# A change to a kernel

A Trainium2 kernel in raw Bass. Each change is traced through the code before it is run; then its result is given, and at the end why.

## The inputs

From the reference program:

~~~python
D_MODEL = 1024
BATCH = 1
SEQ = 512
DEPTH = 2
DEC_BATCH = 1
DEC_SEQ = 32
PAST_LEN = 256
CHUNK = 64
Q_BLOCK = 128
HEAD_DIM = 64
N_DIFF_HEADS = D_MODEL // 256
N_SB_HEADS = D_MODEL // 128
N_FOX_HEADS = D_MODEL // HEAD_DIM
DIFF_W = N_DIFF_HEADS * 2 * HEAD_DIM
SB_W = N_SB_HEADS * HEAD_DIM
FOX_W = N_FOX_HEADS * HEAD_DIM
ROPE_DIM = HEAD_DIM // 4
ROPE_THETA = 500000.0
N_EXPERTS = 16
N_GROUPS = 4
EXPERTS_PER_GROUP = N_EXPERTS // N_GROUPS
TOP_K = 2
D_EXPERT = D_MODEL // 2
N_EVEN = (DEPTH + 1) // 2
N_ODD = DEPTH // 2
FORGET_BIAS_INIT = 3.0
EPS = 1e-6
kernel_name = 'hybrid_stream_diff_sb_fox_moe_step'
_drawn_inputs = setup_inputs
def setup_inputs(seed: int = 0) -> dict:
    key = jax.random.key(seed)
    ks = iter(jax.random.split(key, 40))
    def nrm(shape, scale=1.0):
        return jax.random.normal(next(ks), shape, jnp.float32) * scale
    D = D_MODEL
    return {
        'x_prompt': nrm((BATCH, SEQ, D)),
        'x_sample': nrm((DEC_BATCH, DEC_SEQ, D)),
        'c_prompt': nrm((BATCH, D)),
        'c_sample': nrm((DEC_BATCH, D)),
        'cache_diff_k': nrm((N_EVEN, DEC_BATCH, PAST_LEN, N_DIFF_HEADS, 2 * HEAD_DIM)),
        'cache_diff_v': nrm((N_EVEN, DEC_BATCH, PAST_LEN, N_DIFF_HEADS, 2 * HEAD_DIM)),
        'cache_sb_k': nrm((N_EVEN, DEC_BATCH, PAST_LEN, N_SB_HEADS, HEAD_DIM)),
        'cache_sb_v': nrm((N_EVEN, DEC_BATCH, PAST_LEN, N_SB_HEADS, HEAD_DIM)),
        'cache_fox_k': nrm((N_ODD, DEC_BATCH, PAST_LEN, N_FOX_HEADS, HEAD_DIM)),
        'cache_fox_v': nrm((N_ODD, DEC_BATCH, PAST_LEN, N_FOX_HEADS, HEAD_DIM)),
        'cache_fox_logf': jax.nn.log_sigmoid(FORGET_BIAS_INIT + nrm((N_ODD, DEC_BATCH, PAST_LEN, N_FOX_HEADS))),
        'w_ada': nrm((DEPTH, D, 6 * D), 0.5 * D ** -0.5),
        'b_ada': nrm((DEPTH, 6 * D), 0.02),
        'norm_mix': 1.0 + nrm((DEPTH, D), 0.02),
        'norm_ffn': 1.0 + nrm((DEPTH, D), 0.02),
        'w_in_even': nrm((N_EVEN, D, 3 * DIFF_W + 3 * SB_W), D ** -0.5),
        'w_out_even': nrm((N_EVEN, DIFF_W + SB_W, D), (DIFF_W + SB_W) ** -0.5),
        'diff_lq1': nrm((N_EVEN, HEAD_DIM), 0.1),
        'diff_lk1': nrm((N_EVEN, HEAD_DIM), 0.1),
        'diff_lq2': nrm((N_EVEN, HEAD_DIM), 0.1),
        'diff_lk2': nrm((N_EVEN, HEAD_DIM), 0.1),
        'diff_subln': 1.0 + nrm((N_EVEN, 2 * HEAD_DIM), 0.02),
        'w_in_odd': nrm((N_ODD, D, 3 * FOX_W + N_FOX_HEADS), D ** -0.5),
        'b_forget': FORGET_BIAS_INIT + nrm((N_ODD, N_FOX_HEADS), 0.1),
        'w_out_odd': nrm((N_ODD, FOX_W, D), FOX_W ** -0.5),
        'w_router': nrm((D, N_EXPERTS), D ** -0.5),
        'b_router': nrm((N_EXPERTS,), 0.01),
        'w_gate': nrm((DEPTH, N_EXPERTS, D, D_EXPERT), D ** -0.5),
        'w_up': nrm((DEPTH, N_EXPERTS, D, D_EXPERT), D ** -0.5),
        'w_down': nrm((DEPTH, N_EXPERTS, D_EXPERT, D), D_EXPERT ** -0.5),
        'norm_final': 1.0 + nrm((D,), 0.02),
    }
def setup_inputs(seed=0):
    import zlib
    import numpy as np
    out = dict(_drawn_inputs(seed))
    spreads = {}
    factors = {}
    for name, (base, spread) in spreads.items():
        noise = np.random.default_rng([zlib.crc32(name.encode()), seed]).standard_normal(out[name].shape)
        drawn = base * np.exp(spread * noise) if base else spread * noise
        out[name] = __import__('jax').numpy.asarray(drawn.astype(out[name].dtype))
    for name, factor in factors.items():
        out[name] = (out[name] * factor).astype(out[name].dtype)
    return out
~~~

## The kernel

This version passes the check below. Parts that the changes do not touch are left out, as marked.

~~~python
from contextlib import ExitStack
import numpy as np
import concourse.bass as bass
from concourse import mybir
F32 = mybir.dt.float32
F32R = mybir.dt.float32r
BF16 = mybir.dt.bfloat16
I32 = mybir.dt.int32
ALU = mybir.AluOpType
ACT = mybir.ActivationFunctionType
X = mybir.AxisListType.X
P = 128
D = 1024
KD = D // P
# ... lines 15 to 19 left out
N_DIFF, N_SB, N_FOX = D // 256, D // 128, D // HD
QKV = 3 * D
CB = 512
NE, NG, EPG = 16, 4, 4
DE = D // 2
KE = DE // P
EPS = 1e-6
NEG = -1e30
LAM_INIT = 0.8 - 0.6
# ... lines 29 to 38 left out
    def __init__(self, eng, sem, base=0):
        self.eng, self.sem, self.base, self.n = eng, sem, base, 0
# ... lines 41 to 48 left out
def encoder_step(nc, a, out, rope_dram):
    ctx = ExitStack()
    with ctx:
        def sb(name, shape, dt=F32):
            return ctx.enter_context(nc.sbuf_tensor(name, shape, dt))
        def sems(prefix, *names):
            return {n: ctx.enter_context(nc.semaphore(f"{prefix}_{n}")) for n in names}
# ... lines 56 to 61 left out
        def r32(ap):
            return bass.AP(tensor=rounded[ap.tensor.name], offset=ap.offset, ap=ap.ap)
# ... lines 64 to 70 left out
        arena = sb_both("arena", [P, TILES * QKV])
        ring = sb_both("ring", [P, 3, KD * CB])
# ... lines 73 to 99 left out
        lam = sb("lam", [P, 8])
# ... lines 101 to 103 left out
        wf = sb_both("wf", [P, 2, 256])
# ... lines 105 to 116 left out
        gates = sb("gates", [P, 2, TILES])
        bank = [ctx.enter_context(nc.psum_tensor(f"bank{i}", [P, 512], F32)) for i in range(8)]
# ... lines 119 to 125 stand in the diff
            phase_no[name] += 1
            eng.drain()
            eng.sem_inc(g["phase"], 1)
            eng.wait_ge(g["phase"], 4 * phase_no[name])
        def settle(eng):
            eng.sem_inc(g["settled"], 1)
        block = ctx.enter_context(nc.Block())
# ... lines 133 to 139 stand in the diff
            PH[n] = 4 * (i + 1)
        def setup_pool(pool):
# ... lines 142 to 154 left out
            pool.memset(silu_c[:, :, :], 0.0).then_inc(g["const"], 1)
            pool.wait_ge(g["const"], 1)
# ... lines 157 to 200 left out
        def rest_sync(sp):
            rest = [
                (wr[:, :, :], a["w_router"].rearrange("(k p) e -> p k e", p=P)),
                (br[:, :], a["b_router"].partition_broadcast(P)),
                (wf[:, 1, 0:P].rearrange("p (k e) -> p k e", e=N_FOX), a["w_in_odd"][0, :, QKV:QKV + N_FOX].rearrange("(k p) e -> p k e", p=P)),
                (bf_t[:, :], a["b_forget"].rearrange("a h -> h a")),
            ]
            for dst, src in rest:
                sp.dma_start(dst, src).then_inc(g["load_rest"], 16)
            sp.dma_start(rope[:, 0:NT, :, :].rearrange("p t a b -> p t (a b)"),
                         rope_dram[0:SEQ, :].rearrange("(t p) c -> p t c", p=P)).then_inc(g["load_rope"], 16)
            sp.dma_start(rope[0:DEC, NT, :, :].rearrange("p a b -> p (a b)"),
                         rope_dram[SEQ:TOK, :]).then_inc(g["load_rope"], 16)
            sp.dma_start(logf[:, 4:6, :], a["cache_fox_logf"][0, 0].rearrange("(t p) h -> p t h", p=P)).then_inc(g["load_rope"], 16)
        AD = sems("ada", "w0", "w1", "bias", "mv", "row", "spread", "shift", "stored", "mix", "ffn", "out")
# ... lines 216 to 227 left out
        def ada_store_before(sp, l, c, b):
            sp.wait_ge(AD["row"], c)
            sp.dma_start(mod_rows[l, :, bass.ds((b - 1) * CB, CB)], ada_row[:, :]).then_inc(AD["stored"], 16)
# ... lines 231 to 234 left out
        def ada_matvec(pe, c, acc):
            for h in range(2):
# ... lines 237 to 239 left out
                last.then_inc(AD["mv"], 1)
# ... lines 241 to 245 left out
        def ada_add(dve, c, acc):
            dve.wait_ge(AD["mv"], 2 * c + 2)
            dve.wait_ge(AD["bias"], 16 * c + 16)
            ada_rows(dve, ada_row, acc).then_inc(AD["row"], 1)
        def mod_load(sp, l, v, dst, sem):
# ... lines 251 to 274 stand in the diff
            norm_load(sp, l)
        def norm_load(sp, l):
            sp.dma_start(normg, a["norm_mix"][l, :].partition_broadcast(P)).then_inc(AD["mix"], 16)
        def out_load(sp, l):
# ... lines 279 to 281 left out
            sp.dma_start(normg, a["norm_ffn"][l, :].partition_broadcast(P)).then_inc(AD["ffn"], 16)
            mod_load(sp, l, 5, bc[:, G2], "ffn")
        def ada_pe(pe):
            pe.sem_inc(AD["w0"], 48)
            pe.sem_inc(AD["w1"], 48)
            for c in range(4):
# ... lines 288 to 301 stand in the diff
            pe.wait_ge(AD["row"], c + 1)
            if c >= 2:
                pe.wait_ge(AD["shift"], 2 * c - 2)
            for grp in range(2):
# ... lines 306 to 308 left out
                nc.tensor.matmul(spread_bank(c, grp)[0:n, :], ident[0:2, grp:grp + 1].to_broadcast([2, n]), pre_row[:, CB * c:CB * c + CB],
                                 start=True, stop=True).then_inc(AD["spread"], 1)
        def ada_act(act):
            act.preload_act_table_set("natural_log_exp_and_others")
            act.wait_ge(g["load_x"], 32)
            for j in range(TILES):
                row_rstd(act, 0, j)
            for c in range(2):
                for grp in range(2):
# ... lines 318 to 326 stand in the diff
                    n = (P, DEC)[grp]
                    dve.wait_ge(AD["spread"], 2 * c + grp + 1)
                    cc = slice(CB * (c - 2), CB * (c - 1))
                    ins = dve.scalar_tensor_tensor(out=mod1[0:n, 1, grp, cc], in0=spread_bank(c, grp)[0:n, :], scalar=1.0,
# ... lines 331 to 346 stand in the diff
        NORM_NO = {"norm_mix0": 0, "norm_ffn0": 1, "norm_mix1": 2, "norm_ffn1": 3}
# ... lines 348 to 354 left out
        def row_rstd(act, o, j, summed=None):
            s, t = NORM, TILE_ORDER[j]
# ... lines 357 to 364 left out
            act.activation(z, ss[0:r, t:t + 1], ACT.Ln, scale=1.0 / D, bias=eps[0:r, :]).then_inc(s["self"], 1)
# ... lines 366 to 406 left out
                dve.tensor_copy(sample_T[:, 4 * half:4 * half + 4, :], row_turned(0, half)).then_inc(s["smp"], 1)
        def row_pool(pool, l):
            s, o = NORM, 2 * l
            for flat in (hT_flat, hT2_flat):
                pool.tensor_copy(r32(flat[:, KD * TOK:HT_LEN]), ones[:, 0:P - DEC])
            for j in (0, 2, 4):
                t = TILE_ORDER[j]
                r = rows(t)
                pool.wait_ge(s["scaled"], TILES * o + j + 1)
                pool.tensor_tensor(h_rows[0:r, t, :], h_rows[0:r, t, :], scale_shift(f"norm_mix{l}", t)[1],
                                   ALU.add).then_inc(s["shifted"], 1)
# ... lines 418 to 465 left out
        NB, BW = 8, 3 * P
        UNITS = NB * TILES
        DIFF_UNITS = N_DIFF * TILES
        SAMPLE = SEQ
        FU = sems("fu", "raw0", "raw1", "hi", "lo", "mm", "smp", "ev_a", "ev_v", "ev_s")
# ... lines 471 to 479 left out
        def fuse_load(sp, l, b):
            g_b = NB * l + b
            if b >= 1:
                sp.wait_ge(FU["lo"], 4 * g_b)
                sp.wait_ge(FU["smp"], g_b)
            if l == 1:
                w = a["w_in_odd"][0][:, 0:QKV].rearrange("(k p) (s c) -> p k s c", p=P, s=3)
                c0 = P * b
            else:
                w = a["w_in_even"][0][:, 3 * CB * (b // N_DIFF):3 * CB * (b // N_DIFF + 1)].rearrange("(k p) (s c) -> p k s c", p=P, s=3)
                c0 = P * (b % N_DIFF)
            for h in range(2):
                dst = fu_raw[:, 4 * BW * h:4 * BW * (h + 1)].rearrange("p (k s c) -> p k s c", k=4, s=3)
                for k in range(4):
                    sp.dma_start(dst[:, k, :, :], w[:, 4 * h + k, :, c0:c0 + P]).then_inc(FU[f"raw{h}"], 16)
# ... lines 495 to 501 left out
        def fuse_low(dve, l, b, q):
            dve.wait_ge(FU["hi"], 4 * (NB * l + b) + q + 1)
            c = slice(2 * BW * q, 2 * BW * (q + 1))
            dve.tensor_tensor(r32(fu_lo[b % 2][:, c]), fu_raw[:, c], f32(fu_hi[b % 2][:, c]), ALU.subtract).then_inc(FU["lo"], 1)
        def fuse_product(pe, l, n, k0, k1):
# ... lines 507 to 514 left out
            hi, lo = r32(by_row(fu_hi[b % 2])), r32(by_row(fu_lo[b % 2]))
# ... lines 516 to 588 left out
        F0 = sems("f0", "past0", "past1", "lam", "rope_self", "roped", "tr", "tr_ev", "o_ev")
        DF = sems("df", "s", "m", "e", "self_v", "w", "pt", "pt_ev", "pv", "sq", "ss", "self_a", "rs", "normed")
        SB = sems("sb", "z", "self_a", "e", "sp", "r", "tri", "w", "pv")
# ... lines 592 to 636 left out
        def even_pool(pool):
            heads = lambda n: a["cache_" + n][0, 0].rearrange("(t p) h d -> p t (h d)", p=P)
            def past(i):
# ... lines 640 to 646 left out
                pool.dma_start(f0_pk[i % 2], heads(n + "_k")[:, :, c0:c0 + P]).then_inc(F0[f"past{i % 2}"], 16)
                pool.dma_start(f0_pv[i % 2], heads(n + "_v")[:, :, c0:c0 + P]).then_inc(F0[f"past{i % 2}"], 16)
            def store(b):
                prompt_rows_out(pool, b)
                sample_rows_out(pool, b)
                if b < N_DIFF:
                    pool.wait_ge(F0["roped"], 2 * b + 2)
# ... lines 654 to 661 left out
            def running(v):
                m, t = v // TILES, v % TILES
                s, j = f0_p[v % 2], NT - 1 - t
                pool.wait_ge(SB["sp"], 2 * v + 2)
                if t == 0 and m >= 1:
                    pool.wait_ge(SB["tri"], 2 * (v - 1))
                pool.tensor_copy(sb_r[:, :, P * j:P * j + P], s[:, :, 0:P]).then_inc(SB["r"], 1)
                if t >= 1:
# ... lines 670 to 677 stand in the diff
            for i in range(NB):
                store(i)
                if 1 <= i < NB - 1:
                    past(i + 1)
# ... lines 682 to 688 stand in the diff
                    pe.wait_ge(DF["pt_ev"], u + 1)
                else:
                    pe.wait_ge(SB["w"], 2 * (u - DIFF_UNITS) + 2)
            def turn_q_k(i):
                if i >= 1:
                    unit_free(TILES * i - 2)
                if i < N_DIFF:
                    pe.wait_ge(F0["roped"], 2 * i + 1)
                else:
                    prompt_rows_out(pe, i)
                for n in range(2):
                    transpose_to(fx_bank(TILES * i, n), [(fu_rows[i % 2][:, t, P * n:P * n + P], P) for t in range(NT)],
                                 P).then_inc(F0["tr"], 1)
            def turn_rest(i):
                if i < N_DIFF:
                    pe.wait_ge(F0["roped"], 2 * i + 2)
                else:
                    sample_rows_out(pe, i)
                pe.wait_ge(F0[f"past{i % 2}"], 32 * (i // 2) + 32)
# ... lines 708 to 751 left out
            def diff_values(u):
# ... lines 753 to 766 left out
                last.then_inc(DF["pv"], 1)
            def sb_logits(u):
# ... lines 769 to 774 left out
                for h in range(2):
# ... lines 776 to 782 stand in the diff
                        nc.tensor.matmul(fx_bank(u, h)[:, DEC * n:DEC * n + DEC], f0_kT[half, P * (6 - n):P * (7 - n)],
                                         f0_qT[half, SEQ:TOK], start=n == 0, stop=False, skip_group_check=True)
                for h in range(2):
                    nc.tensor.matmul(fx_bank(u, h)[:, 0:DEC], ident_b[:, :], strict_b[:, 0:DEC], start=False, stop=True,
                                     skip_group_check=True).then_inc(SB["z"], 1)
            def sb_later(u):
                v, t = u - DIFF_UNITS, u % TILES
                m, j = v // TILES, NT - 1 - t
                n = SEQ - P * j if t < NT else 3 * DEC
                for h in range(2):
                    b, s = fx_bank(u, h), f0_p[v % 2][:, h, :]
                    pe.wait_ge(SB["sp"], 2 * v + h + 1)
# ... lines 795 to 802 left out
                    elif t >= 1:
                        pe.wait_ge(SB["r"], 5 * m + SB_R[t - 1])
# ... lines 805 to 836 left out
            def norm_sum(m):
                pe.wait_ge(DF["sq"], m + 1)
                if m < N_DIFF:
                    pe.wait_ge(F0["tr_ev"], 3 * (m + N_DIFF) + 3)
# ... lines 841 to 850 left out
            for u in range(UNITS):
                i, t = u // TILES, u % TILES
                n = u + TILES + 1
                if t == NT:
# ... lines 855 to 860 left out
                    else:
                        out_product(pe, 0, 0, 0, OUT_KS[0][2:6])
# ... lines 863 to 869 stand in the diff
                else:
# ... lines 871 to 886 left out
                    elif t == 0:
                        norm_sum(i - N_DIFF)
                    elif t == 1 and i == NB - 1:
                        norm_sum(N_DIFF)
                    elif t == 2:
# ... lines 892 to 894 left out
                            pe.wait_ge(AD["row"], ada_chunk(i, 0) + 1)
# ... lines 896 to 902 stand in the diff
                r, n = rows(t), nkeys(t)
                if u >= 2:
                    act.wait_ge(DF["pt"], u - 1)
                for c in range(2):
                    o = 8 * (u % 2) + c
                    act.wait_ge(DF["m"], 2 * u + c + 1)
                    act.activation(f0_p[u % 2][0:r, c, 0:n], fx_bank(u, c)[0:r, 0:n], ACT.Exp, scale=1.0,
                                   bias=small[0:r, o:o + 1], accum_out=small[0:r, o + 2:o + 3]).then_inc(DF["e"], 1)
            def diff_turned(u):
# ... lines 912 to 914 left out
                if u >= 1:
                    act.wait_ge(DF["pv"], u)
                if t < NT:
                    act.activation(f0_pt[0][:, 0:r * n], fx_bank(u, 0)[:, 0:r * n], ACT.Copy).then_inc(DF["pt_ev"], 1)
                else:
                    act.activation(f0_pt[0][:, 0:2 * r], fx_bank(u, 0)[:, 0:2 * r], ACT.Copy)
                    act.activation(f0_pt[0][0:DEC, 2 * r:3 * r], fx_bank(u, 0)[0:DEC, 2 * r:3 * r],
                                   ACT.Copy).then_inc(DF["pt_ev"], 1)
# ... lines 923 to 965 left out
            def q_out(i):
                act.wait_ge(F0["tr"], 3 * i + 1)
                if i >= 1:
                    scores_done(i)
                act.activation(f0_qT[:, 0:SEQ], fx_bank(TILES * i, 0)[:, :], ACT.Copy, scale=HD ** -0.5).then_inc(F0["tr_ev"], 1)
            def late_out(i):
                act.wait_ge(F0["tr"], 3 * i + 3)
                act.activation(f0_kT[:, SEQ:SEQ + PAST + DEC], bank[7][:, 0:PAST + DEC], ACT.Copy)
                act.activation(f0_qT[:, SEQ:TOK], bank[7][:, PAST + DEC:PAST + 2 * DEC], ACT.Copy,
                               scale=HD ** -0.5).then_inc(F0["tr_ev"], 1)
            def norm_square(m):
                if m < N_DIFF:
                    act.wait_ge(F0["o_ev"], 2 * m + 1)
                    if m >= 1:
                        act.wait_ge(DF["normed"], m)
                    act.activation(df_sq, mixT[:, m, 0:SEQ], ACT.Square).then_inc(DF["sq"], 1)
                else:
                    act.wait_ge(F0["o_ev"], 2 * N_DIFF)
                    act.activation(df_sq_s.rearrange("p (h c) -> p h c", c=DEC), mixT[:, 0:N_DIFF, SEQ:TOK], ACT.Square).then_inc(DF["sq"], 1)
            def norm_scale(m):
                z, n = (df_sq, SEQ) if m < N_DIFF else (df_sq_s, P)
                act.wait_ge(DF["ss"], m + 1)
                act.activation(z, bank[7][:, 0:n], ACT.Ln, scale=1.0 / P, bias=eps[:, :]).then_inc(DF["self_a"], 1)
# ... lines 989 to 995 stand in the diff
            row_high(act, 0, 1)
# ... lines 997 to 1001 left out
            fuse_rows_act(act, 0, 2)
# ... lines 1003 to 1008 stand in the diff
                i, t = u // TILES, u % TILES
# ... lines 1010 to 1014 left out
                if t < NT:
# ... lines 1016 to 1023 left out
                    elif t == 1:
                        norm_scale(i - N_DIFF)
                    elif t == 2 and i == NB - 1:
# ... lines 1027 to 1030 left out
                else:
                    if i + 1 < NB:
                        q_out(i + 1)
                    second(u)
                    if i + 1 < NB:
# ... lines 1036 to 1042 stand in the diff
                r, n = rows(t), nkeys(t)
                for c in range(2):
# ... lines 1045 to 1047 left out
            def diff_weights(u):
# ... lines 1049 to 1053 left out
                dve.tensor_scalar(small[0:r, o + 5:o + 6], small[0:r, o + 5:o + 6], lam[0:r, 2:3], None, ALU.mult)
# ... lines 1055 to 1057 left out
            def sb_soft(u):
                v, t = u - DIFF_UNITS, u % TILES
                n = P * (t + 1) if t < NT else 3 * DEC
                for h in range(2):
                    s = f0_p[v % 2][:, h, 0:n]
                    dve.wait_ge(SB["e"], 2 * v + h + 1)
                    dve.scalar_tensor_tensor(out=s, in0=fx_bank(u, h)[:, 0:n], scalar=0.0, in1=s, op0=ALU.max,
                                             op1=ALU.add).then_inc(SB["sp"], 1)
# ... lines 1066 to 1090 left out
            def k_out(i):
                dve.wait_ge(F0["tr"], 3 * i + 2)
                if i >= 1:
                    if i - 1 < N_DIFF:
                        dve.wait_ge(DF["s"], 2 * TILES * i)
                    else:
                        dve.wait_ge(SB["z"], 2 * TILES * (i - N_DIFF))
                dve.tensor_copy(f0_kT[:, 0:SEQ], fx_bank(TILES * i, 1)[:, :]).then_inc(F0["tr_ev"], 1)
            def mixed(i, late):
                u = TILES * i + (TILES if late else NT)
                if i < N_DIFF:
                    dve.wait_ge(DF["pv"], u)
                else:
                    dve.wait_ge(SB["pv"], u - DIFF_UNITS)
                if late:
                    dve.tensor_copy(mixT[:, i, SEQ:TOK], bank[6][:, 0:DEC]).then_inc(F0["o_ev"], 1)
                else:
                    dve.tensor_copy(mixT[:, i, 0:SEQ], bank[6][:, :]).then_inc(F0["o_ev"], 1)
            def norm_apply(m):
# ... lines 1110 to 1114 left out
                dve.scalar_tensor_tensor(out=o, in0=o, scalar=subg[:, :], in1=z, op0=ALU.mult, op1=ALU.mult).then_inc(DF["normed"], 1)
            lk = Link(dve, DF["self_v"])
            rl = Link(dve, F0["rope_self"])
# ... lines 1118 to 1128 stand in the diff
            row_shift(dve, 0, 3)
            row_low(dve, 0, 1)
            row_scale(dve, 0, 4)
            row_low(dve, 0, 2)
            row_low(dve, 0, 3)
            fuse_rows_dve(dve, 0, 1)
# ... lines 1135 to 1144 stand in the diff
                i, t = u // TILES, u % TILES
                fuse_rows_dve(dve, 0, u + TILES)
# ... lines 1147 to 1150 left out
                if t < NT:
                    if is_diff(u + 1):
                        diff_maxima(u + 1)
                    if i + 2 < NB:
                        fuse_low(dve, 0, i + 2, t)
# ... lines 1156 to 1162 left out
                    elif t == 3 and i == NB - 1:
# ... lines 1164 to 1167 left out
                else:
# ... lines 1169 to 1172 left out
                    if i + 1 < NB:
                        k_out(i + 1)
# ... lines 1175 to 1181 stand in the diff
        FG_DVE = {"biased": 1, "logf": 2, "second": 3, "rest": 4, "first": 5}
        FX = sems("fx", "past0", "past1", "tr", "tr_ev", "s", "m", "e", "p", "pt", "pt_ev", "pv", "o_ev", "self_v")
# ... lines 1184 to 1195 left out
        def fox_sync(sp):
            ck = a["cache_fox_k"][0, 0].rearrange("(t p) h d -> p t (h d)", p=P)
            cv = a["cache_fox_v"][0, 0].rearrange("(t p) h d -> p t (h d)", p=P)
            def past(i):
                if i >= 2:
                    sp.wait_ge(FX["tr"], 3 * (i - 2) + 3)
                    sp.wait_ge(FX["pv"], TILES * (i - 1))
# ... lines 1203 to 1215 left out
            sp.wait_ge(NORM["shift_v"], 6)
# ... lines 1217 to 1222 left out
            for i in range(NB):
                store(i)
                if i + 2 < NB:
                    fuse_load(sp, 1, i + 2)
# ... lines 1227 to 1235 left out
            ada_store_before(sp, 1, 24, 12)
        def fox_pool(pool):
# ... lines 1238 to 1244 stand in the diff
                for k in range(KD):
                    w_hi, w_lo = (r32(wf[:, i, N_FOX * k:N_FOX * k + P]) for i in range(2))
                    for acc, c0, c1 in ((bank[7], 0, SEQ), (bank[6], SEQ, TOK)):
                        r_hi, r_lo = r32(hT[:, k, c0:c1]), r32(hT2[:, k, c0:c1])
                        last = split_product(acc[:, 0:c1 - c0], w_hi, w_lo, r_hi, r_lo, k == 0, k == KD - 1)
                last.then_inc(FG["pe"], 1)
                pe.wait_ge(g["load_rope"], 48)
# ... lines 1252 to 1333 left out
            for u in range(UNITS):
                i, t = u // TILES, u % TILES
                n = u + TILES + 1
                if t == NT:
# ... lines 1338 to 1343 left out
                    else:
                        out_product(pe, 1, 0, 0, OUT_KS[1][4:6])
# ... lines 1346 to 1352 stand in the diff
                else:
                    scores(u + 1)
# ... lines 1355 to 1364 left out
                    if i == NB - 1 and t == NT - 1:
                        out_product(pe, 1, 0, 0, OUT_KS[1][0:4])
                    values(u)
                    if t == 1:
# ... lines 1369 to 1375 stand in the diff
                r, n = rows(t), nkeys(t)
                if u >= 2:
                    act.wait_ge(FX["pt"], 2 * (u - 2) + 2)
                for h in range(2):
                    c = 4 * (u % 2) + h
                    act.wait_ge(FX["m"], 2 * u + h + 1)
                    act.activation(fx_p[u % 2][h][0:r, 0:n], fx_bank(u, h)[0:r, 0:n], ACT.Exp, scale=1.0,
                                   bias=small[0:r, c:c + 1], accum_out=small[0:r, c + 2:c + 3]).then_inc(FX["e"], 1)
            def turned(u):
                t = u % TILES
                r, n = rows(t), len(key_tiles(t))
                if u >= 1:
                    act.wait_ge(FX["pv"], u)
                for h in range(2):
                    act.wait_ge(FX["pt"], 2 * u + h + 1)
                    if t < NT:
                        act.activation(fx_pt[h][:, 0:r * n], fx_bank(u, h)[:, 0:r * n], ACT.Copy).then_inc(FX["pt_ev"], 1)
                    else:
                        act.activation(fx_pt[h][:, 0:2 * r], fx_bank(u, h)[:, 0:2 * r], ACT.Copy)
                        act.activation(fx_pt[h][0:DEC, 2 * r:3 * r], fx_bank(u, h)[0:DEC, 2 * r:3 * r],
                                       ACT.Copy).then_inc(FX["pt_ev"], 1)
# ... lines 1397 to 1435 left out
            act.activation(d3_b[64:64 + N_FOX, :], fg_res, ACT.Copy).then_inc(FG["act"], 1)
            act.wait_ge(FG["pe"], FG_PE["turned"])
            act.activation(logf[:, 0:NT, :], bank[4][:, 0:NT * N_FOX].rearrange("p (t h) -> p t h", h=N_FOX), ACT.Copy)
            act.activation(logf[0:DEC, 6, :], bank[4][0:DEC, NT * N_FOX:TILES * N_FOX], ACT.Copy).then_inc(FG["act"], 1)
            for u in range(UNITS):
# ... lines 1441 to 1454 left out
                else:
                    if i + 1 < NB:
                        q_out(i + 1)
# ... lines 1458 to 1464 stand in the diff
                r, n = rows(t), nkeys(t)
# ... lines 1466 to 1469 left out
            def normed(u):
# ... lines 1471 to 1484 left out
            def mixed(i, late):
                dve.wait_ge(FX["pv"], TILES * i + (TILES if late else NT))
                if late:
                    dve.tensor_copy(mixT[:, i, SEQ:TOK], bank[6][:, 0:DEC]).then_inc(FX["o_ev"], 1)
                else:
                    dve.tensor_copy(mixT[:, i, 0:SEQ], bank[6][:, :]).then_inc(FX["o_ev"], 1)
# ... lines 1491 to 1516 left out
            dve.wait_ge(g["load_rest"], 64)
# ... lines 1518 to 1521 left out
            fuse_low(dve, 1, 1, 2)
            fuse_low(dve, 1, 1, 3)
            fuse_rows_dve(dve, 1, 3)
            dve.wait_ge(FG["act"], FG_ACT["log"])
            dve.scalar_tensor_tensor(out=fg_logf, in0=fg_y, scalar=0.0, in1=fg_e, op0=ALU.min, op1=ALU.subtract).then_inc(FG["dve"], 1)
            dve.wait_ge(FG["dve"], FG_DVE["logf"])
            lk.do(dve.tensor_copy(fg_late[:, PAST:PAST + DEC], fg_logf[:, SEQ:TOK]))
            dve.tensor_tensor_scan(fg_cum[:, 0:SEQ], ones[0:N_FOX, 0:1].to_broadcast([N_FOX, SEQ]), fg_logf[:, 0:SEQ], 0.0,
# ... lines 1530 to 1536 stand in the diff
            dve.wait_ge(FG["dve"], FG_DVE["second"])
            dve.tensor_tensor(fg_res, fg_res, d2_b[0:N_FOX, :], ALU.subtract).then_inc(FG["dve"], 1)
# ... lines 1539 to 1541 left out
            for u in range(UNITS):
                i, t = u // TILES, u % TILES
                fuse_rows_dve(dve, 1, u + TILES)
                if t == 0:
                    if i >= 1:
                        mixed(i - 1, True)
                    normed(u)
                if t < NT:
                    maxima(u + 1)
                    if i + 2 < NB:
                        fuse_low(dve, 1, i + 2, t)
                    if t == 3:
                        ada_add(dve, i + 16, bank[7])
                    normed(u + 1)
# ... lines 1556 to 1558 left out
                else:
                    mixed(i, False)
                    if i + 1 < NB:
# ... lines 1562 to 1568 stand in the diff
        OUT_TILES = (0, NT, 1, 2, 3)
        OUT_POOL = (0, 1, 2)
        W0, MIX, W1 = ([(c, q) for q in range(4)] for c in ("w0", "mix", "w1"))
        OUT_PIECES = (W0 + [MIX[2], MIX[0], MIX[1], MIX[3]] + W1, W0 + MIX + W1)
        def out_piece(piece):
# ... lines 1574 to 1577 left out
            n, cc = (0 if c == "w0" else 1), slice(2 * CB * q, 2 * CB * (q + 1))
            return out_hi[n][:, cc], ring[:, 1 - n, cc], ring[:, 1 - n, cc]
        def out_split(l, *pieces):
            return 12 * l + max(OUT_PIECES[l].index(v) for v in pieces) + 1
        def out_load_block(sp, l, n):
            sp.wait_ge(FU["mm"], NT * NB * (l + 1))
            sp.dma_start(ring[:, 1 - n, :].rearrange("p (k c) -> p k c", k=KD),
                         a["w_out_even" if l == 0 else "w_out_odd"][0][:, CB * n:CB * n + CB].rearrange("(k p) c -> p k c", p=P)
                         ).then_inc(OUT[f"w{n}"], 16)
        def out_high(act, l, i):
            c, q = OUT_PIECES[l][i]
# ... lines 1589 to 1596 stand in the diff
        def out_low(dve, l, i):
# ... lines 1598 to 1603 stand in the diff
            if j >= 2:
                pe.wait_ge(OUT["ev"], 10 * l + 2 * (j - 2) + n + 1)
            for k in ks:
# ... lines 1607 to 1617 stand in the diff
                eng.wait_ge(out_sems[f"kv{l}_{n}"], 16 * 2 * NB)
        def out_pe(pe, l):
            s, o = NORM, 2 * l + 1
            name = f"norm_ffn{l}"
            def turn(j):
# ... lines 1623 to 1631 left out
                for half in range(2):
                    for k in range(4):
# ... lines 1634 to 1641 stand in the diff
                    out_product(pe, l, j, 0, OUT_KS[l])
                    router_logits(pe, name, j - 2)
                out_product(pe, l, j, 1, OUT_KS[l])
# ... lines 1645 to 1648 left out
            phase_end("pe", pe)
        def out_act(act, l):
            s, o = NORM, 2 * l + 1
            act.preload_act_table_set("natural_log_exp_and_others")
            act.activation(r32(hT2_flat[:, KD * TOK:HT_LEN]), ones[:, 0:P - DEC], ACT.Copy)
            for i in range(7, 12):
                out_high(act, l, i)
            def evacuate(j):
                act.wait_ge(s["tr"], 10 * o + 2 * j + 1)
                act.activation(hT[:, 0:4, cols(OUT_TILES[j])], turned(j, 0), ACT.Copy).then_inc(s["ev_a"], 1)
            for j, t in enumerate(OUT_TILES):
                r = rows(t)
                z = rstd[0:r, t:t + 1]
                act.wait_ge(OUT["add"], 5 * l + j + 1)
# ... lines 1663 to 1696 left out
                dve.tensor_tensor(x[0:r, t, :], x[0:r, t, :], tmp[0:r, :], ALU.add).then_inc(OUT["add"], 1)
# ... lines 1698 to 1989 left out
        def moe_pe(pe, l):
# ... lines 1991 to 2005 left out
            def gate_or_up(c, n):
# ... lines 2007 to 2013 left out
                hi, lo = (r32(v[c].rearrange("p (k c) -> p k c", k=KD)) for v in (m_high, m_low))
# ... lines 2015 to 2027 left out
            def down_before(n, last_down=False):
                pe.wait_ge(s["al"], n)
                hi, lo = (r32(v[slab_of("d", last_down)].rearrange("p (k c) -> p k c", k=KE)) for v in (m_high, m_low))
# ... lines 2031 to 2212 left out
        def final_dve(dve):
            dve.wait_ge(AD["mix"], 96 + 16)
            combine(dve, 1, 0)
            for j, t in enumerate(TILE_ORDER):
# ... lines 2217 to 2219 left out
                dve.wait_ge(NORM["rstd"], 4 * TILES + j + 1)
                dve.scalar_tensor_tensor(out=h_rows[0:r, t, :], in0=x[0:r, t, :], scalar=rstd[0:r, t:t + 1],
                                         in1=nf[0:r, :], op0=ALU.mult, op1=ALU.mult).then_inc(NORM["scaled"], 1)
            phase_end("dve", dve)
        def final_sync(sp):
            for j, t in enumerate(TILE_ORDER):
                sp.wait_ge(NORM["scaled"], 4 * TILES + j + 1)
# ... lines 2227 to 2232 left out
        def _(sp):
            setup_sync(sp)
            ada_sync(sp)
            for l in range(2):
                if l == 0:
# ... lines 2238 to 2244 stand in the diff
            final_sync(sp)
        @block.tensor
        def _(pe):
            phase_end("pe", pe)
# ... lines 2249 to 2282 left out
                moe_dve(dve, l)
            final_dve(dve)
# ... lines 2285 to 2291 stand in the diff
                else:
# ... lines 2293 to 2296 left out
            phase_end("pool", pool)
_INS = ["x_prompt", "x_sample", "c_prompt", "c_sample", "cache_diff_k", "cache_diff_v", "cache_sb_k", "cache_sb_v",
        "cache_fox_k", "cache_fox_v", "cache_fox_logf", "w_ada", "b_ada", "norm_mix", "norm_ffn", "w_in_even",
# ... lines 2300 to 2333 left out
~~~

## The check

Each version is built for the chip and then run in the instruction-level simulator with its race detector on. The run must end, and the outputs must be finite and agree with the reference within bounds. A version can fail by a data race, a semaphore race, a deadlock, NaN or inf, wrong values, a read of memory that it has not written, or a refusal by the build. The simulator fills memory that was never written with NaN and refuses most reads of bytes that still belong to an earlier tile.

## Change 1, to the kernel above

~~~diff
--- before.py
+++ after.py
@@ -119,7 +119,7 @@
         hT = hT_flat[:, 0:KD * TOK].rearrange("p (k c) -> p k c", k=KD)
         hT2_flat = work[:, 0:HT_LEN]
         hT2 = hT2_flat[:, 0:KD * TOK].rearrange("p (k c) -> p k c", k=KD)
-        g = sems("g", "settled", "phase", "const", "load_x", "load_small", "load_rest", "load_rope", "pre_w", "setup")
+        g = sems("g", "settled", "phase", "const", "load_x", "load_small", "load_rest", "load_rope", "pre_w2", "pre_w3", "wf", "setup")
         out_sems = sems("out", "kv0_0", "kv0_1", "kv1_0", "kv1_1", "y")
         phase_no = {"pe": 0, "act": 0, "dve": 0, "pool": 0}
         def phase_end(name, eng):
@@ -133,7 +133,6 @@
         PH = {}
         order = ["setup"]
         for l in range(2):
-            order += ([f"ada{l}"] if l == 0 else []) + ["even" if l == 0 else "fox"]
             order += [f"out{l}", f"route{l}", f"moe{l}"]
         order += ["final"]
         for i, n in enumerate(order):
@@ -251,24 +250,19 @@
             for grp in range(2):
                 n = (P, DEC)[grp]
                 sp.dma_start(dst[0:n, grp, :], mod_rows[l, grp, D * v:D * v + D].partition_broadcast(n)).then_inc(AD[sem], 16)
-        pre_w = [ring[:, c % 3, :].rearrange("p (k c) -> p k c", k=KD) for c in range(4)]
+        pre_w = [v.rearrange("p (k c) -> p k c", k=KD) for v in (ring[:, 0, :], ring[:, 1, :], ring[:, 2, :], arena[:, 5120:9216])]
         pre_row = arena[0:2, 0:4 * CB]
         def ada_sync(sp):
-            for c in range(4):
-                if c == 3:
-                    sp.wait_ge(AD["mv"], 2)
-                sp.dma_start(pre_w[c], a["w_ada"][0, :, CB * c:CB * c + CB].rearrange("(p k) c -> p k c", k=KD)
-                             ).then_inc(AD[f"w{c % 2}"] if c < 2 else g["pre_w"], 16)
+            sp.dma_start(pre_row, a["b_ada"][0, 0:4 * CB].partition_broadcast(2)).then_inc(AD["bias"], 64)
+            for c, sem in enumerate((AD["w0"], AD["w1"], g["pre_w2"], g["pre_w3"])):
+                sp.dma_start(pre_w[c], a["w_ada"][0, :, CB * c:CB * c + CB].rearrange("(p k) c -> p k c", k=KD)).then_inc(sem, 16)
                 if c == 1:
                     sp.dma_start(x[:, 0:NT, :], a["x_prompt"][0].rearrange("(t p) d -> p t d", p=P)).then_inc(g["load_x"], 16)
                     sp.dma_start(x[0:DEC, NT, :], a["x_sample"][0]).then_inc(g["load_x"], 16)
-                if c == 2:
-                    sp.dma_start(pre_row, a["b_ada"][0, 0:4 * CB].partition_broadcast(2)).then_inc(AD["bias"], 64)
-                    norm_load(sp, 0)
-                    rest_sync(sp)
-                    sp.wait_ge(g["pre_w"], 16)
+            norm_load(sp, 0)
+            fuse_load(sp, 0, 0)
+            rest_sync(sp)
             sp.sem_inc(AD["stored"], 64)
-            fuse_load(sp, 0, 0)
         def mix_load(sp, l):
             mod_load(sp, l, 0, mod1[:, 0], "mix")
             mod_load(sp, l, 1, mod1[:, 1], "mix")
@@ -288,14 +282,13 @@
                 if c < 2:
                     pe.wait_ge(AD[f"w{c}"], 64)
                 else:
-                    pe.wait_ge(g["pre_w"], 16 * (c - 1))
+                    pe.wait_ge(g[f"pre_w{c}"], 16)
                 for k in range(KD):
                     last = ada_products(bank[c], pre_w[c][:, k, :], k, k == 0, k == KD - 1)
                 last.then_inc(AD["mv"], 2)
                 if c >= 1:
                     ada_spread(pe, c - 1)
             ada_spread(pe, 3)
-            phase_end("pe", pe)
         def spread_bank(c, grp):
             return bank[4 + (2 * c + grp) % 4]
         def ada_spread(pe, c):
@@ -318,9 +311,9 @@
                     n = (P, DEC)[grp]
                     act.wait_ge(AD["spread"], 2 * c + grp + 1)
                     act.activation(mod1[0:n, 0, grp, CB * c:CB * c + CB], spread_bank(c, grp)[0:n, :], ACT.Copy).then_inc(AD["shift"], 1)
+        def gate_weights_high(act):
             act.wait_ge(g["load_rest"], 64)
-            act.activation(r32(wf[:, 0, :]), wf[:, 1, :], ACT.Copy).then_inc(g["const"], 1)
-            phase_end("act", act)
+            act.activation(r32(wf[:, 0, :]), wf[:, 1, :], ACT.Copy).then_inc(g["wf"], 1)
         def ada_dve(dve):
             def gain(c):
                 for grp in range(2):
@@ -331,16 +324,23 @@
                                                    in1=normg[0:n, cc], op0=ALU.add, op1=ALU.mult)
                     if c == 3:
                         ins.then_inc(NORM["gain"], 1)
-            for c in range(4):
+            def chunk_row(c):
                 dve.wait_ge(AD["mv"], 2 * c + 2)
                 dve.wait_ge(AD["bias"], 64)
                 ada_rows(dve, pre_row[:, CB * c:CB * c + CB], bank[c]).then_inc(AD["row"], 1)
+            chunk_row(0)
+            chunk_row(1)
+            chunk_row(2)
+            chunk_row(3)
             dve.wait_ge(AD["mix"], 16)
             gain(2)
+            fuse_low(dve, 0, 0, 0)
+            fuse_low(dve, 0, 0, 1)
             gain(3)
-            dve.wait_ge(g["const"], 2)
+            dve.wait_ge(NORM["gain"], 2)
+        def gate_weights_low(dve):
+            dve.wait_ge(g["wf"], 1)
             dve.tensor_tensor(r32(wf[:, 1, :]), wf[:, 1, :], f32(wf[:, 0, :]), ALU.subtract)
-            phase_end("dve", dve)
         h_rows = arena[:, 0:TILES * D].rearrange("p (t d) -> p t d", d=D)
         junk = arena[:, 14336:15360]
         NORM = sems("norm", "square", "rstd", "scaled", "shifted", "tr", "ev_a", "ev_v", "self", "gain", "shift_v", "smp")
@@ -670,8 +670,8 @@
                     pool.wait_ge(SB["tri"], 2 * v + 2)
                     pool.tensor_tensor(sb_r[:, :, P * (j + 1):SEQ], sb_r[:, :, P * (j + 1):SEQ], s[:, :, P:SEQ - P * j],
                                        ALU.add).then_inc(SB["r"], 1)
+            row_pool(pool, 0)
             pool.memset(f0_kT[:, SEQ + PAST + DEC:7 * P], 0.0).then_inc(g["const"], 1)
-            row_pool(pool, 0)
             pool.wait_ge(NORM["gain"], 2)
             past(0)
             past(1)
@@ -682,7 +682,6 @@
                 if i >= N_DIFF:
                     for t in range(3):
                         running(TILES * (i - N_DIFF) + t)
-            phase_end("pool", pool)
         def even_pe(pe):
             def unit_free(u):
                 if is_diff(u):
@@ -776,7 +775,7 @@
                     nc.tensor.matmul(fx_bank(u, h)[:, 0:P], ident_b[:, :], strict_b[:, :], start=False, stop=True,
                                      skip_group_check=True).then_inc(SB["z"], 1)
             def sb_logits_sample(u):
-                pe.wait_ge(g["const"], 3)
+                pe.wait_ge(g["const"], 2)
                 for n in range(3):
                     for h in range(2):
                         half = slice(HD * h, HD * h + HD)
@@ -863,7 +862,7 @@
                     fuse_product(pe, 0, n, 5, 7)
                     values(u)
                     if i == NB - 1:
-                        out_product(pe, 0, 1, 0, OUT_KS[0][0:6])
+                        out_product(pe, 0, 1, 0, OUT_EARLY[0])
                     if i + 1 < NB:
                         first(u + 1)
                     fuse_product(pe, 0, n, 7, KD)
@@ -896,7 +895,6 @@
                         ada_matvec(pe, ada_chunk(i, 1), bank[7])
                     if t < NT - 1:
                         fuse_product(pe, 0, n, 6, KD)
-            phase_end("pe", pe)
         def even_act(act):
             def diff_probs(u):
                 t = u % TILES
@@ -989,7 +987,7 @@
                 act.wait_ge(DF["self_a"], m + 1)
                 act.activation(z, z, ACT.Exp, scale=-0.5).then_inc(DF["rs"], 1)
             act.activation(lam[:, 0:2], lam[:, 0:2], ACT.Exp).then_inc(F0["lam"], 1)
-            act.preload_act_table_set("natural_log_exp_and_others")
+            act.wait_ge(AD["mv"], 6)
             for q in range(4):
                 fuse_high(act, 0, 0, q)
             row_high(act, 0, 0)
@@ -1003,6 +1001,7 @@
             for q in range(4):
                 fuse_high(act, 0, 1, q)
             sample_rows(act, 0, 1, sample_bank(1))
+            gate_weights_high(act)
             q_out(0)
             late_out(0)
             for u in range(UNITS):
@@ -1036,7 +1035,6 @@
                         late_out(i + 1)
                     if N_DIFF - 1 <= i < NB - 1:
                         norm_square(i + 1 - N_DIFF)
-            phase_end("act", act)
         def even_dve(dve):
             def diff_maxima(u):
                 t = u % TILES
@@ -1118,11 +1116,9 @@
             row_scale(dve, 0, 0)
             row_scale(dve, 0, 1)
             row_shift(dve, 0, 1)
-            for q in range(4):
-                fuse_low(dve, 0, 0, q)
-            dve.wait_ge(F0["lam"], 1)
-            dve.tensor_scalar(lam[:, 2:3], lam[:, 1:2], lam[:, 0:1], -LAM_INIT, ALU.subtract, ALU.add)
             row_scale(dve, 0, 2)
+            fuse_low(dve, 0, 0, 2)
+            fuse_low(dve, 0, 0, 3)
             row_sample(dve, 0)
             row_low(dve, 0, 0)
             row_scale(dve, 0, 3)
@@ -1135,10 +1131,13 @@
             row_low(dve, 0, 4)
             for q in range(4):
                 fuse_low(dve, 0, 1, q)
+            dve.wait_ge(F0["lam"], 1)
+            dve.tensor_scalar(lam[:, 2:3], lam[:, 1:2], lam[:, 0:1], -LAM_INIT, ALU.subtract, ALU.add)
             dve.wait_ge(g["load_rope"], 48)
             fuse_rows_dve(dve, 0, 3)
             rope_prompt(0)
             rope_sample(0)
+            gate_weights_low(dve)
             k_out(0)
             diff_maxima(0)
             for u in range(UNITS):
@@ -1175,7 +1174,6 @@
                         if is_diff(u + 1):
                             diff_maxima(u + 1)
             mixed(NB - 1, True)
-            phase_end("dve", dve)
         FG = sems("fg", "pe", "act", "dve", "self_a")
         FG_PE = {"logits": 1, "past": 2, "turned": 3}
         FG_ACT = {"log": 1, "second": 2, "third": 3, "rows": 4}
@@ -1238,7 +1236,6 @@
             row_pool(pool, 1)
             pool.wait_ge(CO["acc"], TILES)
             pool.memset(d3_b[:, :], 0.0).then_inc(g["const"], 1)
-            phase_end("pool", pool)
         def fox_pe(pe):
             def gate_logits():
                 sample_rows_out(pe, NB)
@@ -1346,7 +1343,7 @@
                     fuse_product(pe, 1, n, 5, 7)
                     values(u)
                     if i == NB - 1:
-                        out_product(pe, 1, 1, 0, OUT_KS[1][0:6])
+                        out_product(pe, 1, 1, 0, OUT_EARLY[1])
                     if i + 1 < NB:
                         scores(u + 1)
                     fuse_product(pe, 1, n, 7, KD)
@@ -1369,7 +1366,6 @@
                         ada_matvec(pe, i + 16, bank[7])
                     if t < NT - 1:
                         fuse_product(pe, 1, n, 6, KD)
-            phase_end("pe", pe)
         def fox_act(act):
             def probs(u):
                 t = u % TILES
@@ -1458,7 +1454,6 @@
                     turned(u)
                     if i + 1 < NB:
                         late_out(i + 1)
-            phase_end("act", act)
         def fox_dve(dve):
             def maxima(u):
                 t = u % TILES
@@ -1530,7 +1525,7 @@
                                    ALU.mult, ALU.subtract)
             lk.do(dve.tensor_tensor_scan(fg_cum[:, SEQ:SEQ + PAST + DEC], ones[0:N_FOX, 0:1].to_broadcast([N_FOX, PAST + DEC]),
                                          fg_late, 0.0, ALU.mult, ALU.subtract))
-            dve.wait_ge(g["const"], 4)
+            dve.wait_ge(g["const"], 3)
             lk.do(dve.tensor_copy(d3_b[0:N_FOX, :], fg_cum))
             lk.do(dve.tensor_tensor(fg_res, fg_cum, d3_b[0:N_FOX, :], ALU.subtract))
             dve.tensor_copy(d2_b[0:N_FOX, :], fg_res).then_inc(FG["dve"], 1)
@@ -1562,7 +1557,6 @@
                         k_out(i + 1)
                         maxima(u + 1)
             mixed(NB - 1, True)
-            phase_end("dve", dve)
         OUT = sems("outp", "w0", "w1", "hi", "lo", "mm", "ev", "add")
         out_hi = [ring[:, 2, :], arena[:, 5120:5120 + KD * CB]]
         o_tmp = [arena[:, 10240 + D * i:10240 + D * (i + 1)] for i in range(2)]
@@ -1589,8 +1583,10 @@
             hi, low, whole = out_piece((c, q))
             if c != "mix":
                 act.wait_ge(OUT[c], 16 * l + 16)
-            elif q < 3:
-                act.wait_ge((F0, FX)[l]["o_ev"], 2 * (NB - 2))
+                if c == "w1":
+                    mixer_values(act, l)
+            else:
+                act.wait_ge((F0, FX)[l]["o_ev"], 2 * (NB - 2 if q < 3 else NB))
                 if l == 0 and q < 2:
                     act.wait_ge(DF["normed"], N_DIFF + 1)
             act.activation(r32(hi), whole, ACT.Copy).then_inc(OUT["hi"], 1)
@@ -1598,6 +1594,11 @@
             hi, low, whole = out_piece(OUT_PIECES[l][i])
             dve.wait_ge(OUT["hi"], 12 * l + i + 1)
             dve.tensor_tensor(r32(low), whole, f32(hi), ALU.subtract).then_inc(OUT["lo"], 1)
+        def mixer_values(eng, l):
+            if l == 0:
+                eng.wait_ge(SB["pv"], UNITS - DIFF_UNITS)
+            else:
+                eng.wait_ge(FX["pv"], UNITS)
         def out_product(pe, l, j, n, ks):
             t = OUT_TILES[j]
             hi, lo = (r32(v.rearrange("p (k c) -> p k c", k=KD)) for v in (out_hi[n], ring[:, 1 - n, :]))
@@ -1607,11 +1608,12 @@
                 if j == 0:
                     pe.wait_ge(OUT["lo"], out_split(l, (f"w{n}", k // 2), ("mix", k // 2)))
                 elif j == 1:
-                    pe.wait_ge(OUT["lo"], out_split(l, (f"w{n}", k // 2), *(MIX if k >= 6 else MIX[0:3])))
+                    pe.wait_ge(OUT["lo"], out_split(l, (f"w{n}", k // 2), *(MIX if k >= 5 else MIX[0:3])))
                 last = split_product(bank[2 * n + j % 2][:, :], tile_cols(hT2_flat, k, t), tile_cols(hT_flat, k, t),
                                      hi[:, k, :], lo[:, k, :], k == OUT_KS[l][0], k == KD - 1)
             if ks[-1] == KD - 1:
                 last.then_inc(OUT["mm"], 1)
+        OUT_EARLY = ((4, 0, 1, 2, 3), (0, 1, 2, 3, 4))
         OUT_KS = ((4, 5, 0, 1, 2, 3, 6, 7), (0, 1, 2, 3, 4, 5, 6, 7))
         def kv_stored(eng, l):
             for n in range(2):
@@ -1634,8 +1636,8 @@
                         d0 = P * (4 * half + k)
                         last = nc.tensor.transpose(bank[4 + half][:, P * k:P * k + r], h_rows[0:r, t, d0:d0 + P], ident[0:r, 0:r])
                     last.then_inc(s["tr"], 1)
-            for j in range(2):
-                out_product(pe, l, j, 0, OUT_KS[l][6:])
+            out_product(pe, l, 0, 0, OUT_KS[l][6:])
+            out_product(pe, l, 1, 0, (5, 6, 7))
             out_product(pe, l, 0, 1, OUT_KS[l])
             for j in range(1, TILES):
                 if j >= 2:
@@ -2238,7 +2240,11 @@
                     even_sync(sp)
                 else:
                     fox_sync(sp)
-                sp.wait_ge(g["phase"], PH["even" if l == 0 else "fox"])
+                sp.wait_ge(FU["lo"], 4 * NB * (l + 1))
+                sp.wait_ge(FU["smp"], NB * (l + 1))
+                mixer_values(sp, l)
+                if l == 0:
+                    sp.wait_ge(DF["normed"], N_DIFF + 1)
                 sp.wait_ge(AD["stored"], 16 * (16 if l == 0 else 24))
                 out_load(sp, l)
                 moe_sync(sp, l)
@@ -2285,7 +2291,6 @@
         @block.gpsimd
         def _(pool):
             setup_pool(pool)
-            phase_end("pool", pool)
             for l in range(2):
                 if l == 0:
                     even_pool(pool)
~~~

### Trace

1. Hunks in order.
- Semaphores: `pre_w` splits into `pre_w2`/`pre_w3`, and `wf` is new.
- `order` loses ada0, even and fox.
- `pre_w[3]` moves from ring slot 0 to `arena[:, 5120:9216]`. `ada_sync` loses its waits, and `fuse_load(sp, 0, 0)` and the bias load come earlier.
- `ada_pe` waits per chunk and loses its phase end.
- The `wf` high/low splits move into even_act/even_dve.
- `ada_dve`: four rows first, then the gains with `fuse_low` between, then a wait on `gain` 2.
- even_pool: the `f0_kT` memset goes after `row_pool`. The `const` targets drop by one.
- even_act: the preload is replaced by `act.wait_ge(AD["mv"], 6)`.
- even_dve: `fuse_low` and `lam` are reordered.
- Phase ends of even and fox go on four engines, and one pool phase end goes from the block.
- `out_high` gets waits, and `mixer_values` is new. `OUT_EARLY` cuts the j=1 early product to k ≤ 4. The SP wait before `out_load` is replaced.

2. Do the phase counts still agree? `PH[n] = 4 * (i + 1)` needs one end per engine per name. Three names go. PE loses the ends of ada, even and fox; ACT and DVE lose the same three; Pool loses the block's one, even and fox. That is three each. Pool's setup end must lie in the unprinted part of `setup_pool`, because the earlier version needed two pool ends there and the block printed one. A hidden use of `PH["even"]` cannot be seen. The counts balance.

3. `const`: the setup memset makes 1. The ACT increment is gone, so the `f0_kT` memset makes 2 and `d3_b` makes 3. The waits are 2 in `sb_logits_sample` and 3 in fox_dve. All increments come from Pool, so no other increment can satisfy them.

4. Weight loads. Chunks 0..2 fill ring slots 0..2 and chunk 3 fills arena 5120..9215. `pre_row` is arena 0..2047 on two partitions, and `junk` starts at 14336, so these are disjoint. Each load has its own semaphore: w0/w1 reach 48+16=64, and the others reach 16. No partial count of one DMA can be filled by another.
Could `fuse_load(0,0)` hit a loaded chunk? In the old order it did not wait for the reads of chunks 1, 2 or 3, so `fu_raw` is outside the ring. It was also unordered with `row_rstd`, so it is off `junk`. Its placement is left out, so overlap with 5120..9215 is not shown.

5. ACT's `fuse_high(act, 0, 0, q)` follows `mv` ≥ 6. `mv` goes up by 2 per chunk, so 6 means chunks 0, 1 and 2 are finished. The four `fu_hi`/`fu_lo` buffers of 8*384=3072 columns total 12288, exactly the ring's size, though their definition is left out. Chunk 3 is no longer in the ring. DVE's `fuse_low` waits `hi`, so it inherits that order.

6. Who orders `row_scale` writing `h_rows` (arena 0..5119) over `pre_row`? `gain(3)` waits spread 7 and 8, the last reads of `pre_row`. It then raises `gain` to 2, which DVE awaits. The `gain(2)` instructions carry no increment but precede `gain(3)` on the strict FIFO vector queue, and the wait covers the same-engine read of `mod1`.

7. Pool's `row_pool` reads the shift half of `mod1`, written by ACT, with no phase between. PE waits `shift` ≥ 2*3-2=4 before spread 3. DVE waits that spread, then scales, and Pool waits `scaled`. All four ACT copies are covered.
The tail copies at the top of `row_pool` have no wait, but the ada stage's printed accesses do not touch columns 4352..4447 of `hT_flat`/`hT2_flat`.
The `f0_kT` memset now follows a wait on `scaled`, hence after PE's chunk 3. `past(0)` follows `gain` 2, also after it.

8. Can this start lock up? DVE issues rows 0..3 before any gain. PE's spread 3 needs row 4, already queued, and shift 4, which ACT issues from chunks 0 and 1. `fuse_low(0,0,0)` needs ACT's fuse_high, which needs `mv` 6 and raw, and stands behind ACT's `load_x` wait and its spread waits for chunks 0 and 1. ACT's later row_high needs turned rows, and DVE reaches row_scale after `fuse_low`s whose highs precede row_high. No cycle.

9. PSUM in the same stretch. Spread banks 4..7 are rewritten for c=2,3 after `shift` 2 and 4. DVE reads banks 4,5 for c=2 and 6,7 for c=3. Row transposes wait for scaled rows, which come after both gains. Banks 0..3 are read by chunk_row earlier in DVE order.

10. `wf`: ACT waits `load_rest` 64 (four DMAs), writes slot 0 and raises `wf` to 1. DVE waits 1, then overwrites slot 1. PE reads it in fox, several phases later. `lam` 2 is written after `F0["lam"]` 1 and before `diff_maxima(0)`, with linked rope work between it and its first use.

11. End of even/fox: the early product for j=1 uses the sample tile. Its 128 stationary columns start at 544k+512. For k=4 that is 2688..2815, reaching into k=5 (MIX[2]). For k=5 it is 3232..3359, reaching k=6 (MIX[3]), which starts at 3264. Early k stops at 4, and k ≥ 5 waits all of MIX. For k=7 it reaches 4447, the tail of ones, only in out_pe. Could ACT's tail rewrite race with that? No j=1 printed product reads the tail before MIX[3], issued by ACT after the rewrite.
Coverage: (4,0,1,2,3)+(5,6,7), and (0..4)+(5,6,7). All eight occur once, with start at `OUT_KS[l][0]`.

12. Mix piece 3 waits `o_ev` 16, and mixed() increments twice for each of the `NB` = 8 blocks. It is only issued at i=7 in `out_act`, after ACT's attention work, so no cycle with DVE's last `mixed`. Early products never need index 7: j=0 early k stays among the first six.

13. w1 high writes arena 5120..9215, attention scratch. `mixer_values` waits SB pv 40-20=20 or FX pv 40, the same totals as `mixed(7, True)`. ACT's preceding MIX[0] already took `normed` 5. Pool's `sb_r` work is awaited by the later matmuls before pv. The K/V store DMAs are handled by `kv_stored`.
Bank 2 for `out_product(l,0,1)` comes after `values(39)`, whose waits on `w` or `pt_ev` cover readers of the score banks. Bank 6 is read by DVE's `mixed`, and later turns and routing depend on OUT add, issued by DVE afterwards.

14. SP before `out_load`: FU lo 32/64, smp 8/16, pv, and normed 5 for layer 0. The counts are reachable. They cover raw reads, sample reads and attention reads. `moe_sync`'s first destinations are left out, as are out_load's middle lines; nothing printed shows a reader that these waits miss.

15. Weighing: no printed access is left unordered, and no wait lacks its increments. The riskiest new access is ACT's w1 write over arena scratch, closed by `mixer_values(act, l)`. Next comes the sample tile spilling into k=6, closed by `MIX if k >= 5`. What remains is the hidden layout (`fu_raw`, setup's use of arena). The forecast is a pass.

Verdict before the run: it passes the check (chance of passing: 75 in 100).

### Result

The version passed the check. It also gave the right result on a Trainium2 chip.

## Why change 1 passed

A near version failed with a data race:

~~~text
RaceCondition: Single-core race (core 0)
READ(arena) without proper synchronization with prior op WRITE(arena) which is DVE instruction #25, but this READ is only synchronized with DVE instructions through #23.
Prior Instruction I-9765 : DVE TensorScalarPtr wait:S[ada_spread]>=6 out=[dt.float32@arena_set+13312:[[15360, 32], [1, 512]]] in=[dt.float32@bank5_set:[[512, 32], [1, 512]], 1, dt.float32@arena_set+9216:[[15360, 32], [1, 512]]] op0=AluOpType.add reverse0=False op1=AluOpType.mult reverse1=False apply_transpose=False is_tensor_scalar_addr=False is_scalar_tensor_tensor=True is_tensor_tensor_scan=False negate_second_output=False 
[cut]
~~~

From that version to this one:

~~~diff
--- before.py
+++ after.py
@@ -338,4 +338,5 @@
             fuse_low(dve, 0, 0, 1)
             gain(3)
+            dve.wait_ge(NORM["gain"], 2)
         def gate_weights_low(dve):
             dve.wait_ge(g["wf"], 1)
@@ -862,5 +863,5 @@
                     values(u)
                     if i == NB - 1:
-                        out_product(pe, 0, 1, 0, OUT_KS[0][0:6])
+                        out_product(pe, 0, 1, 0, OUT_EARLY[0])
                     if i + 1 < NB:
                         first(u + 1)
@@ -1343,5 +1344,5 @@
                     values(u)
                     if i == NB - 1:
-                        out_product(pe, 1, 1, 0, OUT_KS[1][0:6])
+                        out_product(pe, 1, 1, 0, OUT_EARLY[1])
                     if i + 1 < NB:
                         scores(u + 1)
@@ -1608,9 +1609,10 @@
                     pe.wait_ge(OUT["lo"], out_split(l, (f"w{n}", k // 2), ("mix", k // 2)))
                 elif j == 1:
-                    pe.wait_ge(OUT["lo"], out_split(l, (f"w{n}", k // 2), *(MIX if k >= 6 else MIX[0:3])))
+                    pe.wait_ge(OUT["lo"], out_split(l, (f"w{n}", k // 2), *(MIX if k >= 5 else MIX[0:3])))
                 last = split_product(bank[2 * n + j % 2][:, :], tile_cols(hT2_flat, k, t), tile_cols(hT_flat, k, t),
                                      hi[:, k, :], lo[:, k, :], k == OUT_KS[l][0], k == KD - 1)
             if ks[-1] == KD - 1:
                 last.then_inc(OUT["mm"], 1)
+        OUT_EARLY = ((4, 0, 1, 2, 3), (0, 1, 2, 3, 4))
         OUT_KS = ((4, 5, 0, 1, 2, 3, 6, 7), (0, 1, 2, 3, 4, 5, 6, 7))
         def kv_stored(eng, l):
@@ -1635,6 +1637,6 @@
                         last = nc.tensor.transpose(bank[4 + half][:, P * k:P * k + r], h_rows[0:r, t, d0:d0 + P], ident[0:r, 0:r])
                     last.then_inc(s["tr"], 1)
-            for j in range(2):
-                out_product(pe, l, j, 0, OUT_KS[l][6:])
+            out_product(pe, l, 0, 0, OUT_KS[l][6:])
+            out_product(pe, l, 1, 0, (5, 6, 7))
             out_product(pe, l, 0, 1, OUT_KS[l])
             for j in range(1, TILES):
~~~

The easiest place to break is the end of `ada_dve`. The removed `phase_end("dve", dve)` drained DVE and held it before even_dve. Now `row_scale(dve, 0, 0)` can follow `gain(3)` closely, and only `dve.wait_ge(NORM["gain"], 2)` orders it after the gains.

The near version lacked that line. Its message names the prior write: wait `ada_spread` >= 6, which is 2*2+1+1, so `gain(2)` for the sample group, 32 partitions by 512 columns into `mod1`. The later read knew DVE only through #23, while the write is #25. The reader is cut; it is likely the `row_scale` of the sample tile. `gain(3)`, behind #25 on the same queue, raises `NORM["gain"]` to 2, so the wait covers #25.

The deciding rule, that a same-engine read after write on DVE, with no explicit drain between, needs a semaphore, is stated by the Trainium skill's VectorE page and enforced by the message. That page also reports that one intervening DVE op removed the staleness, so harm on a chip from the pair in the message, which has `gain(3)` between, is not shown.

The other lines that differ guard a second place. For j=1, k=5 the stationary columns are 3232..3359, and k=6 starts at 3264, the piece MIX[3] rewrites. `MIX if k >= 5` and `OUT_EARLY` keep that read late. Without them and without phase ends a race is likely, but no message shows it.

The trace in hindsight. The forecast was right. Step 6 decided it: it names the new wait on `gain` 2 and why it also covers the `gain(2)` writes, one of which is the write in the near version's message. Step 11 found the other repaired place, with 3232..3359 against 3264 correct. Recounted: `mv` 6, shift 4, pv 20 and 40, lo 32 and 64, `o_ev` 16, three phase ends per engine. Steps 2, 4, 5 and 14 rested on left-out lines: setup's pool end, the `fu_raw` placement, the `fu_hi`/`fu_lo` definitions, and `moe_sync`'s destinations. The pass settles those doubts for the simulator's race check, and the chip run gave the right result.

To carry over. When a phase barrier with a drain is removed, list each value that one engine wrote before it and the same engine reads after it, and find the semaphore wait that now covers each. Also check operands whose fixed 128-column width runs into the next block that another engine rewrites.
